# A change to a kernel

A Trainium2 kernel in Tile. Each change is traced through the code before it is run; then its result is given, and at the end why.

## The inputs

From the reference program:

~~~python
D_MODEL = 2048
BATCH = 1
SEQ = 512
DEPTH = 2
N_MIXERS = 2
N_RET_LAYERS = (DEPTH + 1) // 2
N_MLA_LAYERS = DEPTH // 2
EPS = 1e-6
ROPE_BASE = 10000.0
BLOCK = 128
RET_HEADS = 8
RET_DK = D_MODEL // RET_HEADS
RET_DV = 2 * RET_DK
RET_WIDTH = RET_HEADS * RET_DV
RET_QK = RET_HEADS * RET_DK
RET_IN = 2 * RET_QK + 2 * RET_WIDTH
MLA_HEADS = 16
MLA_NOPE = 128
MLA_ROPE = 64
MLA_V = 128
MLA_Q_RANK = 512
MLA_KV_RANK = 512
MLA_WIDTH = MLA_HEADS * MLA_V
MLA_IN = MLA_Q_RANK + MLA_KV_RANK + MLA_ROPE + MLA_WIDTH
kernel_name = "hybrid_retention_mla_adaln"
_drawn_inputs = setup_inputs
def setup_inputs(seed: int = 0) -> dict:
    key = jax.random.key(seed)
    ks = jax.random.split(key, 18)
    def w(k, shape, fan_in, gain=1.0):
        return jax.random.normal(k, shape, jnp.float32) * (gain * fan_in ** -0.5)
    def gain(k, shape):
        return 1.0 + 0.05 * jax.random.normal(k, shape, jnp.float32)
    x = jax.random.normal(ks[0], (BATCH, SEQ, D_MODEL), jnp.float32)
    c = jax.random.normal(ks[1], (BATCH, D_MODEL), jnp.float32)
    start = jax.random.randint(ks[2], (BATCH, 1), 0, 1024, dtype=jnp.int32)
    positions = start + jnp.arange(SEQ, dtype=jnp.int32)[None, :]
    return {
        "x": x,
        "c": c,
        "positions": positions,
        "ada_w": w(ks[3], (DEPTH, D_MODEL, 3 * D_MODEL), D_MODEL, 0.5),
        "ada_b": 0.01 * jax.random.normal(ks[4], (DEPTH, 3 * D_MODEL), jnp.float32),
        "norm_g": gain(ks[5], (DEPTH, D_MODEL)),
        "ret_w_in": w(ks[6], (N_RET_LAYERS, D_MODEL, RET_IN), D_MODEL),
        "ret_gn_g": gain(ks[7], (N_RET_LAYERS, RET_WIDTH)),
        "ret_w_out": w(ks[8], (N_RET_LAYERS, RET_WIDTH, D_MODEL), RET_WIDTH),
        "mla_w_in": w(ks[9], (N_MLA_LAYERS, D_MODEL, MLA_IN), D_MODEL),
        "mla_q_norm_g": gain(ks[10], (N_MLA_LAYERS, MLA_Q_RANK)),
        "mla_w_uq": w(ks[11], (N_MLA_LAYERS, MLA_Q_RANK, MLA_HEADS * (MLA_NOPE + MLA_ROPE)), MLA_Q_RANK),
        "mla_kv_norm_g": gain(ks[12], (N_MLA_LAYERS, MLA_KV_RANK)),
        "mla_w_ukv": w(ks[13], (N_MLA_LAYERS, MLA_KV_RANK, MLA_HEADS * (MLA_NOPE + MLA_V)), MLA_KV_RANK),
        "mla_w_out": w(ks[14], (N_MLA_LAYERS, MLA_WIDTH, D_MODEL), MLA_WIDTH),
        "final_norm_g": gain(ks[15], (D_MODEL,)),
    }
def setup_inputs(seed=0):
    import zlib
    import numpy as np
    out = dict(_drawn_inputs(seed))
    spreads = {}
    factors = {'ada_b': 5.757,
     'norm_g': 2.897,
     'ret_gn_g': 5.685,
     'mla_q_norm_g': 8.0,
     'mla_kv_norm_g': 8.0}
    for name, (base, spread) in spreads.items():
        noise = np.random.default_rng([zlib.crc32(name.encode()), seed]).standard_normal(out[name].shape)
        drawn = base * np.exp(spread * noise) if base else spread * noise
        out[name] = jnp.asarray(drawn.astype(out[name].dtype))
    for name, factor in factors.items():
        out[name] = (out[name] * factor).astype(out[name].dtype)
    return out
~~~

## The kernel

This version passes the check below. Parts that the changes do not touch are left out, as marked.

~~~python
import math
from contextlib import ExitStack, contextmanager
import concourse.bass as bass
import concourse.tile as tile
from concourse import mybir
from concourse.masks import make_causal_mask, make_identity
from concourse._compat import with_exitstack
F32 = mybir.dt.float32
F32R = mybir.dt.float32r
I32 = mybir.dt.int32
AF = mybir.ActivationFunctionType
ALU = mybir.AluOpType
AX = mybir.AxisListType
P = 128
T = 512
NT = T // P
D = 2048
KD = D // P
EPS = 1e-6
RH = 8
MH = 16
# ... lines 22 to 62 left out
):
    nc = tc.nc
    PE, ACT, DVE, POOL = nc.tensor, nc.scalar, nc.vector, nc.gpsimd
    x = x[0]
    w_ret_in, w_ret_out = ret_w_in[0], ret_w_out[0]
    w_mla_in, w_uq, w_ukv, w_mla_out = mla_w_in[0], mla_w_uq[0], mla_w_ukv[0], mla_w_out[0]
    base = ctx.enter_context(tc.tile_pool(name="base", bufs=1))
    psum = ctx.enter_context(tc.tile_pool(name="psum", bufs=4, space=bass.MemoryType.PSUM))
    dram = ctx.enter_context(tc.tile_pool(name="dram", bufs=1, space=bass.MemoryType.DRAM))
# ... lines 72 to 75 left out
    sg2_d = dram.tile([D, T], F32, name="sg2_d")
    o2_d = dram.tile([D, T], F32, name="o2_d")
    c_d = dram.tile([1, D], F32, name="c_d")
    def big(name, dt=F32R):
        return base.tile([P, 2, T], dt, tag="big", bufs=16, name=name)
    def k4(name, dt=F32R):
        return base.tile([P, 2, T], dt, tag="k4", bufs=8, name=name)
    def k4b(name, dt=F32R):
        return base.tile([P, 2, T], dt, tag="k4b", bufs=4, name=name)
    def tmp(name, shape=(P, T)):
        return base.tile(list(shape), F32, tag="tmp", bufs=6, name=name)
    def acc(name):
        return psum.tile([P, T], F32, tag="acc", bufs=4, name=name)
    def aux(name):
        return psum.tile([P, T], F32, tag="aux", bufs=4, name=name)
    def small(name, n=1):
        return base.tile([P, n], F32, tag="small", bufs=24, name=name)
    ident = base.tile([P, P], F32, name="ident")
    make_identity(nc, ident)
    mask = base.tile([P, P], F32, name="mask")
    make_causal_mask(nc, mask, mask_val=-1e30)
# ... lines 97 to 103 left out
        DVE.tensor_scalar(out=v, in0=src, scalar1=mul, scalar2=EPS, op0=ALU.mult, op1=ALU.add)
        r = small(f"{name}_r", n)
        POOL.tensor_tensor(out=r, in0=v, in1=mhalf[:, :n], op=ALU.pow)
        return r
    def split(src, hi, lo):
        ACT.copy(hi, src)
        DVE.tensor_sub(lo, src, hi.bitcast(F32))
    def load_w(parts, a, b, name, later=None, where=None):
        raw = base.tile([P, a, b], F32, tag="raw", bufs=3, name=f"{name}_raw")
        for dst, src in parts:
            nc.sync.dma_start(dst(raw), src)
        where = where or (("whi", 3), ("wlo", 3))
        hi, lo = (
            base.tile([P, a, b], F32R, tag=tag, bufs=n, name=f"{name}_{p}") for p, (tag, n) in zip(("hi", "lo"), where)
        )
# ... lines 119 to 123 left out
    def rows(w, u, n, c0, cn):
        return w[u * n * P : (u + 1) * n * P, c0 : c0 + cn].rearrange("(k p) n -> p k n", p=P)
    def whole(raw):
        return raw
    def mm3(o, lhs, rhs, first, last, seeded=False):
        PE.matmul(o, lhs[0], rhs[0], start=first and not seeded, stop=False, skip_group_check=seeded)
        PE.matmul(o, lhs[0], rhs[1], start=False, stop=False, skip_group_check=seeded)
        return PE.matmul(o, lhs[1], rhs[0], start=False, stop=last, skip_group_check=seeded)
    def chunk(units, banks, lhs, rhs, evac, tail=1, order=None, seeded=False):
        nu, nb = len(units), len(banks)
        order = order or range(nb)
        def emit(w, kts, ki, b, first, last):
            mm3(banks[b], lhs(w, ki, kts[ki], b), rhs(w, ki, kts[ki], b), first, last, seeded)
        for ui, (load, kts) in enumerate(units[: nu - tail]):
            w = load()
            steps = [(ki, b) for ki in range(len(kts)) for b in order]
            if ui == 0:
                steps = [(ki, b) for b in order for ki in range(len(kts))]
            for ki, b in steps:
                emit(w, kts, ki, b, ui == 0 and ki == 0, False)
            yield
        ws = [(load(), kts) for load, kts in units[nu - tail :]]
        for b in range(nb):
            for ti, (w, kts) in enumerate(ws):
                for ki in range(len(kts)):
                    emit(w, kts, ki, b, nu == tail and ti == 0 and ki == 0, ti == tail - 1 and ki == len(kts) - 1)
            evac(b, banks[b])
        yield
    def run(gen, n=None, each=None):
        i = 0
        while n is None or i < n:
            if each is not None:
                each(i)
            if next(gen, StopIteration) is StopIteration:
                return
            i += 1
    def w_block(w, ki, b):
        return w[0][:, ki, b * P : (b + 1) * P], w[1][:, ki, b * P : (b + 1) * P]
    def w_row(w, ki):
        return w[0][:, ki, :], w[1][:, ki, :]
    def act_row(t):
        return t[:, 0, :], t[:, 1, :]
    def act_block(t, b):
        return t[:, 0, b * P : (b + 1) * P], t[:, 1, b * P : (b + 1) * P]
# ... lines 168 to 173 left out
    qn_c, kvn_c = vcol[:, 128:132], vcol[:, 132:136]
# ... lines 175 to 193 left out
        ACT.activation(hf, src, AF.Identity, bias=bi, scale=sc)
# ... lines 195 to 198 left out
        pos_i = base.tile([P, T], I32, tag="tmp", bufs=6, name=f"{name}_pi")
# ... lines 200 to 203 left out
        DVE.tensor_scalar(out=r, in0=r, scalar1=rt[:, col : col + 1], scalar2=None, op0=ALU.mult)
        magic = 1.5 * 2.0**23
        DVE.tensor_scalar(out=k, in0=r, scalar1=1.0 / (2 * math.pi), scalar2=magic, op0=ALU.mult, op1=ALU.add)
        DVE.tensor_scalar(out=k, in0=k, scalar1=-magic, scalar2=None, op0=ALU.add)
        yield
        DVE.tensor_scalar(out=kh, in0=k, scalar1=magic * 2048, scalar2=None, op0=ALU.add)
        DVE.tensor_scalar(out=kh, in0=kh, scalar1=-magic * 2048, scalar2=None, op0=ALU.add)
# ... lines 211 to 213 left out
        for _ in range(4):
# ... lines 215 to 221 left out
        DVE.tensor_scalar(out=r, in0=r, scalar1=lim, scalar2=-lim, op0=ALU.min, op1=ALU.max)
        DVE.scalar_tensor_tensor(out=k, in0=r, scalar=-1.0, in1=r, op0=ALU.mult, op1=ALU.max)
        yield
        ACT.activation(sin, r, AF.Sin)
        ACT.activation(cos, k, AF.Sin, bias=rt[:, 3:4], scale=-1.0)
# ... lines 227 to 229 left out
    def head_units(w, n_units, c0, cn, name, kn=2):
        return [
            (
                lambda u=u: load_w([(whole, rows(w, u, kn, c0, cn))], kn, cn, f"{name}_{u}"),
                [u * kn + i for i in range(kn)],
            )
            for u in range(n_units)
        ]
# ... lines 238 to 256 left out
        cn = 384 if kind == "g" else 512
        tags = (("k4b", 4), ("k4b", 4)) if kind == "g" else (("whi", 3), ("wlo", 3))
        raw = base.tile([P, 2, cn], F32, tag="raw", bufs=3, name=f"{kind}0_{u}_raw")
        c0 = {"v": 4096, "g": 8192}.get(kind)
        for dst, src in qk_parts(0, u) if kind == "qk" else [(whole, rows(w_ret_in, u, 2, c0, cn))]:
# ... lines 262 to 309 left out
        for late in (False, True):
# ... lines 311 to 313 left out
        lhs, rhs = first_sets[kind][1](loaded[kind, kt // 2], kt, b)
        passes = [(0, 0), (0, 1), (1, 0)]
        low = passes.pop(2 if kind == "v" else 1)
# ... lines 317 to 326 left out
    A_, V_, T_, S_ = (getattr(mybir.EngineType, e) for e in ("Activation", "DVE", "PE", "SP"))
    @contextmanager
    def behind(*engines):
        with ExitStack() as stack:
            for e in engines:
                ins = next((i for i in reversed(nc.cur_bb.bb.instructions) if i.engine == e), None)
                if ins is not None:
                    stack.enter_context(tc.issue_after(ins))
            yield
    def queued(fn, *args):
        with behind(A_, V_, T_, S_):
            return fn(*args)
# ... lines 339 to 359 left out
    for j, ps in enumerate(c_ps):
# ... lines 361 to 377 left out
        diags.append(l0p.tile([P, P], F32, tag="diag", bufs=4, name=f"x_diag{t}"))
        DVE.tensor_scalar(out=diags[t], in0=ident, scalar1=norm[t], scalar2=None, op0=ALU.mult)
# ... lines 380 to 392 left out
    def transpose(kt):
        ps = aux(f"xT_ps_{kt}")
        for t in range(NT):
            PE.matmul(
                ps[:, t * P : (t + 1) * P],
                xs[t][kt // 8][:, (kt % 8) // 4, (kt % 4) * P : (kt % 4 + 1) * P],
                diags[t], start=True, stop=True,
            )
        return lambda: ACT.copy(xT[kt // 2][:, kt % 2, :], ps)
    for kt in range(6):
        queued(queued(transpose, kt))
    def load_unit(u):
        here, there = ("qk", "v") if u % 2 == 0 else ("v", "qk")
# ... lines 406 to 411 left out
    late = {}
    def prepare_ahead(u, first=None):
        here, there = ("qk", "v") if u % 2 == 0 else ("v", "qk")
        low = queued(prepares[here, u])
# ... lines 416 to 420 left out
        low = queued(make_first, 2 * u)
        queued(sum_mod, 2 * u + 1, 0)
        queued(low)
        low = queued(prepares["g", u])
        late[u] = queued(prepares[there, u])
# ... lines 426 to 428 left out
        low = queued(make_first, 2 * u + 1)
# ... lines 430 to 435 left out
    low = queued(make_first, 0)
    queued(sum_mod, 1, 0)
    queued(low)
    lows = [queued(prepares[kind, 0]) for kind in ("g", "qk")]
    for low in lows:
# ... lines 441 to 447 left out
    low = queued(make_first, 1)
# ... lines 449 to 454 left out
    low = prepare_behind(1)
# ... lines 456 to 458 left out
        here, there = ("qk", "v") if u % 2 == 0 else ("v", "qk")
# ... lines 460 to 468 left out
        for kt in (2 * u, 2 * u + 1):
            queued(products, here, kt)
        for kt in ahead[:1]:
            queued(queued(transpose, kt))
        for kt in (2 * u, 2 * u + 1):
# ... lines 474 to 488 left out
        for kt in ahead[1:]:
# ... lines 490 to 494 left out
    def keep_rows(ps, dst_d, r0, name, func=AF.Identity, own=None):
# ... lines 496 to 499 left out
    def sums_tile(n, more):
        shape = [P, 2, 2, H]
        if n < 8:
            return base.tile(shape, F32R, tag="k4", bufs=8, name=f"sums_{n}")
        if n < 12:
            return base.tile(shape, F32R, tag="k4b", bufs=4, name=f"sums_{n}")
# ... lines 506 to 508 left out
        for f, kt in ((e, 2 * u), (o, 2 * u + 1)):
# ... lines 510 to 526 left out
    class Step:
        def __init__(self, load=None, prepare=None, multiply=None, follow=None, rows=0, sums=None):
            self.units = [(load, prepare)] if load else []
            self.multiply, self.follow = multiply, follow or (lambda: None)
            self.rows, self.sums = rows, sums
            self.beside = {"load": [], "form": [], "multiply": []}
    def plain_steps(nu, kn, parts, cn, name, take, n, lhs, rhs, evac, seeded=False, **kw):
        banks = {}
        def step(u):
            w = {}
            def load():
                w["raw"] = base.tile([P, kn, cn], F32, tag="raw", bufs=3, name=f"{name}_{u}_r")
                for dst, src in parts(u):
                    nc.sync.dma_start(dst(w["raw"]), src)
            def prepare():
                w["hl"] = [
                    base.tile([P, kn, cn], F32R, tag=tag, bufs=3, name=f"{name}_{u}_{tag[1]}") for tag in ("whi", "wlo")
                ]
                split(w["raw"], *w["hl"])
            def multiply():
# ... lines 547 to 552 left out
                for ki, b in order:
                    last = u == nu - 1 and ki == kn - 1
# ... lines 555 to 577 left out
    def seven_steps(h, block, form, raw_tile, part_tiles, finish, rows):
# ... lines 579 to 589 left out
        def step(second, u):
# ... lines 591 to 626 left out
            def multiply():
# ... lines 628 to 687 left out
    steps = plain_steps(
# ... lines 689 to 692 left out
    for h in range(1, RH):
        if h < 6:
            steps += plain_steps(
# ... lines 696 to 698 left out
                rows=lambda u, h=h: int(h > 1),
# ... lines 700 to 702 left out
    def later_modulation(pieces, silu_c, pool, buffers):
        n = 0
        for i, sect, part in pieces:
            name = f"mod_{i}_{sect}_{part}"
            mc = base.tile([P, 2, 8], F32, tag="mod_c", bufs=2, name=f"{name}_c")
            for b in range(8):
                for j in range(2):
# ... lines 710 to 716 left out
                    def add(aw=aw, j=j, b=b, mc=mc, what=(i, sect, part)):
                        DVE.scalar_tensor_tensor(
                            out=aw, in0=aw, scalar=1.0, in1=silu_c[j], op0=ALU.mult, op1=ALU.mult,
                            accum_out=mc[:, j, b : b + 1],
# ... lines 721 to 724 left out
    def use_modulation(i, sect, part, mc):
        both = small(f"mod_{i}_{sect}_{part}_s", 8)
# ... lines 727 to 755 left out
    def l1_tile(tag, bufs, name, shape=(P, T), dt=F32):
# ... lines 757 to 762 left out
    def rope_half(b1, b2, second, dst, name):
        cos, sin = rotary
        t1, t2 = (tmp(f"{name}_t{i}") for i in range(2))
# ... lines 766 to 769 left out
    def retention(h, own, own2=None):
        raws, sg, qk, v, s_hl, aside, ys, yn = {}, [], [], [], [], {}, [], []
# ... lines 772 to 785 left out
                sg.append(l1_tile("sg", 5, f"sg_{h}_{j}"))
                nc.sync.dma_start(sg[j], g_d[h * T + j * P : h * T + (j + 1) * P, :])
        def rope(n, j):
            dst = (own2 or own)(f"qk_{h}_{n}_{j}p")
            rope_half(raws[f"qk{n}0"], raws[f"qk{n}1"], j == 1, dst, f"rope_{h}_{n}_{j}")
            qk.append(dst)
        def scores():
            aside["s"] = []
            for m in range(NT):
                n = T - m * P
                ps = aux(f"s_{h}_{m}")
                for j in range(2):
                    q, k = qk[j], qk[2 + j]
                    mm3(ps[:, :n], act_block(k, m), (q[:, 0, m * P :], q[:, 1, m * P :]), j == 0, j == 1)
                aside["s"].append(ps)
        def decay_scores():
            for m, ps in enumerate(aside["s"]):
# ... lines 803 to 805 left out
                if m < 3:
                    dst = k4b(f"sT_{h}_{m}")
# ... lines 808 to 817 left out
        def values():
            for i in range(NT):
                ps = aux(f"y_{h}_{i}")
                for m in range(i + 1):
                    o = (i - m) * P
                    mm3(ps, (s_hl[m][0][:, o : o + P], s_hl[m][1][:, o : o + P]), act_row(v[m]), m == 0, m == i)
                ys.append(ps)
# ... lines 825 to 846 left out
        def transposes():
            aside["yT"] = []
            for j in range(4):
                ps = aux(f"yT_{h}_{j}")
                for i in range(NT):
                    PE.transpose(ps[:, i * P : (i + 1) * P], yn[i][:, j * P : (j + 1) * P], ident)
                aside["yT"].append(ps)
        def form_input():
            for j, ps in enumerate(aside["yT"]):
                if j % 2 == 0:
                    hi, lo = (big(f"o1_{p}{h}_{j}") for p in "hl")
# ... lines 858 to 886 left out
    def place(pieces, block, first):
# ... lines 888 to 894 left out
    for h in (6, 7):
        block += plain_steps(
            8, 2, qk_parts_of(h), 512, f"qk{h}", acc, 4,
            lambda w, ki, kt, b: w_block(w, ki, b), lambda w, ki, kt, b: act_row(hT[kt]),
            lambda b, ps, h=h: keep_rows(
                ps, qk_d, (4 * h + b) * P, f"qk{h}_st{b}",
                own=tmp,
# ... lines 902 to 911 left out
        kt = 4 * r + b
# ... lines 913 to 923 left out
        kt = 4 * r + b
        nc.sync.dma_start(o1_res[b, r], x_t[kt * P : (kt + 1) * P, :])
    def x1_out(r, b, half=None):
        kt = 4 * r + b
# ... lines 928 to 943 left out
    def o1_unit(n, r, u, kn, cn, where=(("whi", 3), ("wlo", 3))):
        w = []
        def load():
            w.append(base.tile([P, kn, cn], F32, tag="raw", bufs=3, name=f"o1_{n}_{r}_{u}_r"))
# ... lines 948 to 953 left out
    def o1_product(n, w, kt, ki, b, r, c0=0, cols=slice(0, T), last=False):
        a = [p[:, kt % 2, cols] for p in o1_in[n, kt // 2]]
        o = o1_banks[n, r, b][:, cols]
        first = n == 0 and kt == 0
# ... lines 958 to 962 left out
    def round_steps(n, r, done):
        res = []
        for u in range(NU1):
            w, unit = o1_unit(n, r, u, 2, T)
            step = Step()
            step.units = [unit]
            def multiply(u=u, w=w):
# ... lines 970 to 994 left out
        for r, after in zip(cols, [*cols[1:], None]):
# ... lines 996 to 999 left out
    def outs(r, blocks, half=None):
        late = None
        for b in blocks:
# ... lines 1003 to 1005 left out
            late = add
# ... lines 1007 to 1024 left out
        step.units = [[wide[0]], [wide[1]], [wide[2], wide[4]], [wide[3], wide[5]]][u]
# ... lines 1026 to 1043 left out
    def h2_pair(u, half):
        cols = slice(half * H, (half + 1) * H)
        sides = []
        for kt in (2 * u, 2 * u + 1):
# ... lines 1048 to 1054 left out
            hi, lo = (h2[kt][:, a, cols] for a in range(2))
            ACT.activation(hi, t, AF.Identity, bias=b_col[1][:, kt : kt + 1])
            sides.append((kt, t, hi, lo))
        def lows():
# ... lines 1059 to 1063 left out
    def h2_pairs(*which):
        late = None
        for u, half in which:
            lows = h2_pair(u, half)
            if late is not None:
                late()
            late = lows
# ... lines 1071 to 1082 left out
    def tail2():
# ... lines 1084 to 1092 left out
        lows = queued(h2_pair, 0, 0)
# ... lines 1094 to 1096 left out
    def tail3():
        tail_block(0, 0, 1)
        queued(out_behind, 0, 0, 1)
        lows = queued(h2_pair, 1, 0)
# ... lines 1101 to 1144 left out
    rotary2, kr = [], {}
    def l2_tile(tag, bufs, name, shape=(P, T), dt=F32):
        return pools["l2"].tile(list(shape), dt, tag=tag, bufs=bufs, name=name)
    def g2_steps(gi, **kw):
        def evac(b, ps):
            sgs = l2_tile("sg", 3, f"sgs_{gi}_{b}")
            ACT.activation(sgs, ps, AF.Silu)
            r0 = (gi * 4 + b) * P
            POOL.dma_start(sg2_d[r0 : r0 + P, :], sgs)
# ... lines 1154 to 1158 left out
    def ga_half(u, th):
# ... lines 1160 to 1163 left out
        hi, lo = ga[u].w["hl"]
# ... lines 1165 to 1172 left out
    def kr_load():
        kr["raw"] = base.tile([P, KD, 64], F32, tag="raw", bufs=3, name="kr_raw")
        nc.sync.dma_start(kr["raw"], w_mla_in[:, 1024:1088].rearrange("(k p) n -> p k n", p=P))
    def kr_prepare():
        kr["w"] = [base.tile([P, 8, 2, 64], F32R, tag="k4b", bufs=4, name=f"kr_w{i}") for i in range(2)]
# ... lines 1178 to 1187 left out
    def kr_sum():
        other, kr["sum"] = tmp("kr_other"), l2_tile("o2", 2, "kr_sum")
        for i in range(2):
            ACT.copy(other[64 * i : 64 * i + 64, :], kr["ps"][64 - 64 * i : 128 - 64 * i, :])
        DVE.tensor_add(kr["sum"], kr["ps"], other)
    def rope_quads(ps, t1, name):
        sw = tmp(f"{name}_sw")
        for qd in range(4):
            ACT.copy(sw[32 * qd : 32 * qd + 32, :], ps[32 * (qd ^ 1) : 32 * (qd ^ 1) + 32, :])
        DVE.tensor_mul(t1, ps, rotary2[0])
        DVE.tensor_mul(sw, sw, rotary2[1])
        DVE.tensor_add(t1, t1, sw)
        return t1
    def kr_rope():
        kr["f"] = rope_quads(kr["sum"], l2_tile("o2", 2, "kr_f"), "kr")
# ... lines 1203 to 1210 left out
    front = [Step() for _ in range(3)]
    steps[-1].units = ga[0].units
    front[0].units = ga[1].units
    front[1].units = ga[2].units
    front[0].multiply = front0
    front[1].multiply = lambda: (ga_half(2, 0), ga_half(0, 1), queued(h2_pairs, (3, 0), (3, 1), (4, 0)))
    front[2].multiply = lambda: (ga_half(1, 1), ga_half(2, 1), queued(h2_pairs, (4, 1), (5, 0), (5, 1)))
    steps += front + ga[3:]
    ga[3].beside["form"].append(lambda: h2_pairs((6, 0), (6, 1)))
    ga[4].beside["form"].append(lambda: h2_pairs((7, 0), (7, 1)))
    ga[6].units.append((kr_load, kr_prepare))
    ga[6].beside["multiply"].append(kr_products)
    ga[7].beside["form"].append(kr_sum)
    g1 = g2_steps(1)
    g1[0].beside["form"].append(kr_rope)
    steps += g1
    def staged2(name):
        f = [l2_tile("pp", 5, f"{name}{i}", (P, 2, H)) for i in range(2)]
        return f
    def more2(shape, name):
        return l2_tile("pt", 4, name, shape, F32R)
    for u, step in enumerate((ga[5], ga[7], g1[0], g1[2], g1[3], g1[5], g1[6], g1[7])):
        step.beside["form"].append(lambda u=u: form_sums(u, h2, sums2, staged2, more2))
    latent = {}
    def latent_rows(x_, s_, y_, m4, m5):
        for n, tag, bufs in (("q", "pp", 5), ("kv", "sg", 3)):
            latent[n] = [l2_tile(*(("pp", 5) if n == "q" or t == 3 else ("sg", 3)), f"{n}_{t}") for t in range(NT)]
        for n, ps in (("q", x_), ("kv", s_)):
            for b in range(2):
                ACT.copy(latent[n][b], ps[b])
# ... lines 1241 to 1247 stand in the diff
        latent[n, "r"] = rsqrt(ss, NT, 1.0 / 512, f"{n}_r")
    def latent_scale(n):
        for t in range(NT):
            r, v = latent[n, "r"][:, t : t + 1], latent[n][t]
            if t % 2:
                ACT.activation(v, v, AF.Identity, scale=r)
            else:
                DVE.tensor_scalar(out=v, in0=v, scalar1=r, scalar2=None, op0=ALU.mult)
    def latent_transposes(n):
        latent[n, "ps"] = []
        for j in range(4):
            ps = aux(f"{n}T_{j}")
            for t in range(NT):
                PE.transpose(ps[:, t * P : (t + 1) * P], latent[n][t][:, j * P : (j + 1) * P], ident)
            latent[n, "ps"].append(ps)
    def latent_parts(n, g_c):
        latent[n, "T"] = []
        for j, ps in enumerate(latent[n, "ps"]):
            dst = k4(f"{n}T_{j}")
            ACT.activation(dst[:, 0, :], ps, AF.Identity, scale=g_c[:, j : j + 1])
            DVE.scalar_tensor_tensor(
                out=dst[:, 1, :], in0=ps, scalar=g_c[:, j : j + 1], in1=dst[:, 0, :].bitcast(F32),
                op0=ALU.mult, op1=ALU.subtract,
            )
            latent[n, "T"].append(dst)
    wc = w_mla_in[:, 0:1024].rearrange("k (j n) -> k j n", j=2)
    turns2 = turns(
        ((lambda: pools["l2"], "bw", 2), (lambda: base, "raw", 3)),
        ((lambda: pools["l2"], ("bm", "bm"), 2), *3 * ((lambda: base, ("whi", "wlo"), 3),)),
    )
    steps += seven_steps(
        "c", lambda kt, j: wc[kt * P : (kt + 1) * P, j, :], lambda n, u, b: form(h2, sums2, n, u, b), *turns2,
# ... lines 1280 to 1291 stand in the diff
        while "l1" not in pools:
            yield None
        l1p = pools["l1"]
        yield from later_modulation([(1, 1, n) for n in range(2)], load_c(l1p, "odd1", 2), l1p, [("odd0", 2)])
        while "l2" not in pools:
            yield None
        yield from later_modulation(
            [(1, 2, n) for n in range(2)], load_c(base, "k4b", 4), pools["l2"], [("bw", 2), ("pt", 4), ("pt", 4)]
        )
    later = all_rows()
    loads = [load for step in steps for load, _ in step.units]
    fetched = []
    def prepare_for(i):
        units = steps[i].units if i < len(steps) else ()
        with behind(V_, A_):
            for _, prepare in units:
                prepare()
        return len(units)
    with behind(S_):
        for load in loads[:3]:
            load()
    n_loaded = 3
    n_prepared = prepare_for(0)
    for b in range(4):
        queued(keep_rows, qk0[b], qk_d, b * P, f"qk0_st{b}", AF.Identity, in_turn(b))
    for b in range(3):
        queued(keep_rows, g0[b], g_d, b * P, f"g0_st{b}", AF.Silu, tmp)
    for i, step in enumerate(steps):
# ... lines 1320 to 1327 left out
        with behind(S_):
            while n_loaded < min(n_prepared + 3, len(loads)):
                loads[n_loaded]()
                n_loaded += 1
            if i in (n_p, n_l2):
                pool, tables, n0 = (pools["l1"], rotary, 0) if i == n_p else (pools["l2"], rotary2, 2)
                for n, name in enumerate(("cos", "sin")):
# ... lines 1335 to 1338 left out
        n_prepared += prepare_for(i + 1)
        with behind(V_, A_):
            for form_ in step.beside["form"]:
                form_()
        with behind(T_):
            step.multiply()
        with behind(T_):
            for multiply in step.beside["multiply"]:
                multiply()
        with behind(V_, A_):
            for add in fetched:
                add()
            fetched = []
            if step.sums is not None:
                form_sums(step.sums, hT, sums1, staged1, more1)
        if i + 1 < len(steps):
            for _ in range(steps[i + 1].rows):
                with behind(S_):
                    fetched += [f for f in (next(later, None),) if f is not None]
        with behind(V_, A_, T_):
            step.follow()
    for adds in (fetched, later):
# ... lines 1361 to 1497 stand in the diff
            nc.sync.dma_start(o2_in[u], o2_d[u * 2 * P : (u + 1) * 2 * P, :].rearrange("(k p) n -> p k n", p=P))
        hi, lo = k4b(f"o2_h{r}_{u}"), k4b(f"o2_l{r}_{u}")
        split(o2_in[u], hi, lo)
        return hi, lo
    o2_split = {}
    def o2_unit(r, u, kn, cn, where=None):
        wt = load_w([(whole, rows(w_mla_out, u, kn, r * T, cn))], kn, cn, f"o2_w{r}_{u}", where=where)
        k = r, u * kn // 2
        if k not in o2_split:
            o2_split[k] = o2_parts(*k)
        return wt, o2_split[k]
    def o2_moving(w, kt, cols=slice(0, T)):
        return tuple(a[:, kt % 2, cols] for a in w[1])
    def o2_out(kt, ps, half=None):
        cols = slice(0, T) if half is None else slice(half * H, (half + 1) * H)
        if kt not in o2_res:
            tag, bufs = ("sg", 3) if kt >= 13 else ("pp", 5)
            o2_res[kt] = l2p.tile([P, T], F32, tag=tag, bufs=bufs, name=f"o2_xr{kt}")
            nc.sync.dma_start(o2_res[kt], x1_d[kt * P : (kt + 1) * P, :])
        v = x2[kt // 2][:, kt % 2, cols]
        DVE.scalar_tensor_tensor(
            out=v, in0=ps[:, cols], scalar=gate_c[1][:, kt : kt + 1], in1=o2_res[kt][:, cols],
            op0=ALU.mult, op1=ALU.add,
# ... lines 1521 to 1523 left out
        else:
            sq = tmp(f"x2_sq{kt}_{half}")[:, cols]
            ACT.activation(sq, v, AF.Square)
            DVE.tensor_add(ss2[:, cols], ss2[:, cols], sq)
        ACT.activation(v, v, AF.Identity, scale=final_c[:, kt : kt + 1])
    for r in range(2):
        run(
            chunk(
                [(lambda u=u: o2_unit(r, u, 2, T), [2 * u, 2 * u + 1]) for u in range(KD // 2)],
                [(acc, aux)[r](f"o2_{r}_{b}") for b in range(4)],
                lambda w, ki, kt, b: w_block(w[0], ki, b), lambda w, ki, kt, b: o2_moving(w, kt),
# ... lines 1535 to 1538 left out
    banks2 = [(acc, aux)[b // 4](f"o2_2_{b}") for b in range(8)]
    ends = []
    def o2_product(u, w, b, cols=slice(0, T)):
        for i, j in ((0, 0), (0, 1), (1, 0)):
            PE.matmul(
# ... lines 1544 to 1612 left out
~~~

## The check

Each version is built for the chip and then run in the instruction-level simulator with its race detector on. The run must end, and the outputs must be finite and agree with the reference within bounds. A version can fail by a data race, a semaphore race, a deadlock, NaN or inf, wrong values, a read of memory that it has not written, or a refusal by the build. The simulator fills memory that was never written with NaN and refuses most reads of bytes that still belong to an earlier tile. Tile gives a tile its slot at its first write; tiles of one tag take their slots in the order in which the code first writes them, while other ready work may be reordered; a deadlock over slots is found when the kernel is built.

## Change 1, to the kernel above

~~~diff
--- before.py
+++ after.py
@@ -1241,7 +1241,10 @@
         for b in range(2):
             DVE.tensor_add(latent["q"][2 + b], m4[b], y_[b])
             DVE.tensor_add(latent["kv"][2 + b], m5[b], y_[b])
+    qn_s = base.tile([P, NT], F32, name="qn_s")
     def latent_norm(n):
+        if n == "q":
+            DVE.tensor_scalar(out=qn_s, in0=qn_c, scalar1=192.0**-0.5, scalar2=None, op0=ALU.mult)
         ss = small(f"ss_{n}", NT)
         for t in range(NT):
             ACT.activation(tmp(f"{n}_sq{t}"), latent[n][t], AF.Square, accum_out=ss[:, t : t + 1])
@@ -1280,12 +1283,220 @@
         latent_rows, lambda second, u: 0,
     )
     g23 = g2_steps(2, rows=lambda u: 2) + g2_steps(3, rows=lambda u: 2)
-    for i, n, g_c in ((0, "q", qn_c), (1, "kv", kvn_c)):
+    for i, n, g_c in ((0, "q", qn_s), (1, "kv", kvn_c)):
         g23[i].beside["form"].append(lambda n=n: latent_norm(n))
         g23[i + 1].beside["form"].append(lambda n=n: latent_scale(n))
         g23[2 + 2 * i].beside["multiply"].append(lambda n=n: latent_transposes(n))
         g23[3 + 2 * i].beside["form"].append(lambda n=n, g_c=g_c: latent_parts(n, g_c))
     steps += g23
+    NPR = MH // 2
+    heads2, krope = {}, []
+    def rope_swap(ps, name):
+        sw = tmp(f"{name}_sw")
+        for qd in range(4):
+            ACT.copy(sw[32 * qd : 32 * qd + 32, :], ps[32 * (qd ^ 1) : 32 * (qd ^ 1) + 32, :])
+        return sw
+    def rope_turn(ps, sw, name):
+        t1 = tmp(f"{name}_t1")
+        DVE.tensor_mul(t1, ps, rotary2[0])
+        DVE.tensor_mul(sw, sw, rotary2[1])
+        DVE.tensor_add(t1, t1, sw)
+        return t1
+    def rope_highs(t1, dst):
+        for s in range(2):
+            own = slice(64 * s, 64 * s + 64)
+            ACT.copy(dst[own, s, :], t1[own, :])
+    def rope_lows(t1, dst):
+        for s in range(2):
+            own, other = (slice(64 * (s ^ j), 64 * (s ^ j) + 64) for j in range(2))
+            DVE.tensor_sub(dst[other, s, :], t1[own, :], dst[own, s, :].bitcast(F32))
+    unit_raw, unit_parts = {}, {}
+    def unit_load(kind, pr, u):
+        cn = 384 if kind == "uq" else 512
+        raw = unit_raw[kind, pr, u] = base.tile([P, 2, cn], F32, tag="raw", bufs=3, name=f"{kind}_{pr}_{u}_r")
+        w = w_uq if kind == "uq" else w_ukv
+        nc.sync.dma_start(raw, rows(w, u, 2, pr * cn, cn))
+    def unit_prepare(kind, pr, u):
+        raw = unit_raw.pop((kind, pr, u))
+        cn, tags = (384, (("whi", 3), ("wlo", 3))) if kind == "uq" else (512, 2 * (("k4b", 4),))
+        hi, lo = unit_parts[kind, pr, u] = [
+            base.tile([P, 2, cn], F32R, tag=t, bufs=n, name=f"{kind}_{pr}_{u}_{i}") for i, (t, n) in enumerate(tags)
+        ]
+        if kind == "ukv":
+            split(raw, hi, lo)
+            return
+        r4 = raw.rearrange("p k (s n) -> p k s n", s=2)
+        for o0, n, i0 in ((256, 64, 128), (0, 128, 0)):
+            split(
+                r4[:, :, :, i0 : i0 + n],
+                *(a[:, :, o0 : o0 + 2 * n].rearrange("p k (s n) -> p k s n", s=2) for a in (hi, lo)),
+            )
+    def unit(kind, pr, u):
+        return lambda: unit_load(kind, pr, u), lambda: unit_prepare(kind, pr, u)
+    unit_order = [(kind, pr, u) for pr in range(1, NPR) for kind in ("uq", "ukv") for u in range(2)]
+    unit_state = [0, 0]
+    def units_ahead():
+        with behind(S_):
+            while unit_state[0] < min(unit_state[1] + 3, len(unit_order)):
+                unit_load(*unit_order[unit_state[0]])
+                unit_state[0] += 1
+    def next_unit(kind):
+        if unit_state[1] < len(unit_order) and unit_order[unit_state[1]][0] == kind:
+            queued(unit_prepare, *unit_order[unit_state[1]])
+            unit_state[1] += 1
+            units_ahead()
+    def uq_products(pr, b):
+        ps = heads2[pr]["uq", b] = acc(f"uq_{pr}_{b}")
+        for kt in range(4):
+            mm3(ps, w_block(unit_parts["uq", pr, kt // 2], kt % 2, b), act_row(latent["q", "T"][kt]), kt == 0, kt == 3)
+    def uk_products(pr, b):
+        ps = heads2[pr]["uk", b] = acc(f"uk_{pr}_{b}")
+        for kt in range(4):
+            w = tuple(a[:, kt % 2, b * 256 : b * 256 + P] for a in unit_parts["ukv", pr, kt // 2])
+            mm3(ps, w, act_row(latent["kv", "T"][kt]), kt == 0, kt == 3)
+    def uv_products(pr, j):
+        ps = heads2[pr]["uv", j] = acc(f"uv_{pr}_{j}")
+        for t in (2 * j, 2 * j + 1):
+            for kt in range(4):
+                w = tuple(
+                    a[:, kt % 2].rearrange("p (s n) -> p s n", s=2)[:, :, 128:256] for a in unit_parts["ukv", pr, kt // 2]
+                )
+                o = ps[:, (t % 2) * 256 : (t % 2 + 1) * 256]
+                mm3(o, act_block(latent["kv", "T"][kt], t), w, kt == 0, kt == 3)
+    def part_pair(pr, key, b):
+        dst = heads2[pr][key, b, "T"] = big(f"{key}T_{pr}_{b}")
+        split(heads2[pr][key, b], dst[:, 0, :], dst[:, 1, :])
+    def part_values(pr, j):
+        v = base.tile([P, 2, 2, 256], F32R, tag="big", bufs=16, name=f"v2_{pr}_{j}")
+        heads2[pr]["v", j] = v
+        split(heads2[pr]["uv", j].rearrange("p (t n) -> p t n", t=2), v[:, :, 0, :], v[:, :, 1, :])
+    def attend(h):
+        pr, s = h // 2, h % 2
+        own = heads2[pr]
+        ps, p_, nb, pt, side = [], [], [], [], {}
+        def scores(i):
+            n = (i + 1) * P
+            ps.append(aux(f"a_{h}_{i}"))
+            qn, kn, qr = own["uq", s, "T"], own["uk", s, "T"], own["qr"]
+            mm3(ps[i][:, :n], act_block(qn, i), (kn[:, 0, :n], kn[:, 1, :n]), True, False)
+            for a in range(2):
+                PE.matmul(ps[i][:, :n], qr[:, s, i * P : n], krope[0][:, a, :n], start=False, stop=a == 1)
+        def exps(i):
+            n = (i + 1) * P
+            if i == 0:
+                side["sm"] = small(f"sm_{h}", NT)
+                if s == 0:
+                    p_.extend(l2_tile("pp", 5, f"p_{h}_{j}") for j in range(NT))
+                else:
+                    both = [l2_tile("bm", 2, f"p_{h}_{j}", (P, 2, T)) for j in range(2)]
+                    p_.extend(both[j // 2][:, j % 2, :] for j in range(NT))
+            DVE.tensor_add(ps[i][:, i * P : n], ps[i][:, i * P : n], mask)
+            nb.append(small(f"nb_{h}_{i}"))
+            DVE.tensor_reduce(out=nb[i], in_=ps[i][:, :n], axis=AX.X, op=ALU.max, negate=True)
+            ACT.activation(p_[i][:, :n], ps[i][:, :n], AF.Exp, bias=nb[i], accum_out=side["sm"][:, i : i + 1])
+        def normalise():
+            rs = small(f"rs_{h}", NT)
+            DVE.reciprocal(rs, side["sm"])
+            for i in range(NT):
+                v, r = p_[i][:, : (i + 1) * P], rs[:, i : i + 1]
+                if s == 0:
+                    ACT.activation(v, v, AF.Identity, scale=r)
+                else:
+                    DVE.tensor_scalar(out=v, in0=v, scalar1=r, scalar2=None, op0=ALU.mult)
+        place = [(0, 0), (1, 0), (2, 0), (1, 384)]
+        def transposes():
+            side["pT"] = [aux(f"pT_{h}_{j}") for j in range(3)]
+            for j, ms in ((0, (0,)), (1, (1, 3)), (2, (2,))):
+                for m in ms:
+                    for i in range(m, NT):
+                        o = place[m][1] + (i - m) * P
+                        PE.transpose(side["pT"][j][:, o : o + P], p_[i][:, m * P : (m + 1) * P], ident)
+        def split_pt(j):
+            w = 256 if j == 2 else 512
+            pt.append(l2_tile("pt", 4, f"pt_{h}_{j}", (P, 2, T), F32R))
+            split(side["pT"][j][:, :w], pt[j][:, 0, :w], pt[j][:, 1, :w])
+        def load_gate():
+            side["sg"] = l2_tile("sg", 3, f"sg2_{h}")
+            nc.sync.dma_start(side["sg"], sg2_d[h * P : (h + 1) * P, :])
+        def values():
+            po = side["o"] = aux(f"o_{h}")
+            for m in range(NT):
+                j, o = place[m]
+                w = T - m * P
+                mm3(
+                    po[:, m * P :], tuple(own["v", m // 2][:, m % 2, a, s * P : (s + 1) * P] for a in range(2)),
+                    (pt[j][:, 0, o : o + w], pt[j][:, 1, o : o + w]), m == 0, m == NT - 1,
+                )
+        def result():
+            o2 = l2_tile("o2", 2, f"o2_{h}")
+            DVE.tensor_mul(o2, side["o"], side["sg"])
+            POOL.dma_start(o2_d[h * P : (h + 1) * P, :], o2)
+        return scores, exps, normalise, transposes, split_pt, load_gate, values, result
+    def attention_step(pr):
+        nx = pr + 1
+        here = [attend(2 * pr + s) for s in range(2)] if pr >= 0 else ()
+        both = heads2[nx] = {}
+        units_ahead()
+        if here:
+            (sc0, ex0, no0, tr0, sp0, lg0, va0, re0), (sc1, ex1, no1, tr1, sp1, lg1, va1, re1) = here
+            queued(lg0)
+            queued(lg1)
+            for i in range(NT):
+                queued(sc0, i)
+            for i in range(NT):
+                queued(ex0, i)
+            next_unit("ukv")
+            queued(no0)
+        queued(uq_products, nx, 2)
+        if here:
+            for i in range(NT):
+                queued(sc1, i)
+            for i in range(NT):
+                queued(ex1, i)
+            next_unit("ukv")
+        for b in range(2):
+            queued(uq_products, nx, b)
+        if here:
+            queued(no1)
+        sw = queued(rope_swap, both["uq", 2], f"qr_{nx}")
+        queued(part_pair, nx, "uq", 0)
+        t1 = queued(rope_turn, both["uq", 2], sw, f"qr_{nx}")
+        queued(part_pair, nx, "uq", 1)
+        if here:
+            queued(tr0)
+            for j in range(3):
+                queued(sp0, j)
+        both["qr"] = big(f"qr_{nx}")
+        queued(rope_highs, t1, both["qr"])
+        queued(rope_lows, t1, both["qr"])
+        for b in range(2):
+            queued(uk_products, nx, b)
+            queued(part_pair, nx, "uk", b)
+        next_unit("uq")
+        if here:
+            queued(va0)
+            queued(re0)
+            queued(tr1)
+            queued(sp1, 0)
+        next_unit("uq")
+        if here:
+            for j in (1, 2):
+                queued(sp1, j)
+        for j in range(2):
+            queued(uv_products, nx, j)
+            queued(part_values, nx, j)
+        if here:
+            queued(va1)
+            queued(re1)
+    def krope_parts():
+        krope.append(big("kr"))
+        split(kr["f"], krope[0][:, 0, :], krope[0][:, 1, :])
+    first = Step(multiply=lambda: (queued(krope_parts), attention_step(-1)))
+    first.units = [unit("ukv", 0, u) for u in range(2)]
+    steps[-1].units += [unit("uq", 0, u) for u in range(2)]
+    steps.append(first)
+    for pr in range(NPR - 1):
+        steps.append(Step(multiply=lambda pr=pr: attention_step(pr)))
     def all_rows():
         pieces = [(i, s_, n) for i, s_ in ((0, 2), (1, 0)) for n in range(2)]
         yield from later_modulation(pieces, load_c(lpp, "bm", 2), lpp, [("bw", 2)])
@@ -1361,137 +1572,31 @@
         for add in adds:
             add()
     l2p = pools["l2"]
-    cqT, ckvT = latent["q", "T"], latent["kv", "T"]
-    krope = big("kr")
-    split(kr["f"], krope[:, 0, :], krope[:, 1, :])
-    def rope_queries(ps, dst, name):
-        t1 = rope_quads(ps, tmp(f"{name}_t1"), name)
-        for s in range(2):
-            own, other = (slice(64 * (s ^ j), 64 * (s ^ j) + 64) for j in range(2))
-            ACT.copy(dst[own, s, :], t1[own, :])
-            DVE.tensor_sub(dst[other, s, :], t1[own, :], dst[own, s, :].bitcast(F32))
-    scale = 192.0**-0.5
-    def attention(h, qn, qr, kn, v, s):
-        pn = []
+    last = [attend(2 * NPR - 2 + s) for s in range(2)]
+    def scored(pieces):
+        scores, exps, normalise = pieces[:3]
+        pieces[5]()
         for i in range(NT):
-            n = (i + 1) * P
-            ps = aux(f"a_{h}_{i}")
-            mm3(ps[:, :n], act_block(qn, i), (kn[:, 0, :n], kn[:, 1, :n]), True, False)
-            for a in range(2):
-                PE.matmul(ps[:, :n], qr[:, s, i * P : n], krope[:, a, :n], start=False, stop=a == 1)
-            DVE.tensor_add(ps[:, i * P : n], ps[:, i * P : n], mask)
-            mx = small(f"mx_{h}_{i}")
-            DVE.tensor_reduce(out=mx, in_=ps[:, :n], axis=AX.X, op=ALU.max)
-            nb = small(f"nb_{h}_{i}")
-            DVE.tensor_scalar(out=nb, in0=mx, scalar1=-scale, scalar2=None, op0=ALU.mult)
-            p_ = l2p.tile([P, T], F32, tag="pp", bufs=5, name=f"p_{h}_{i}")
-            sm = small(f"sm_{h}_{i}")
-            ACT.activation(p_[:, :n], ps[:, :n], AF.Exp, bias=nb, scale=scale, accum_out=sm)
-            rs = small(f"rs_{h}_{i}")
-            DVE.reciprocal(rs, sm)
-            DVE.tensor_scalar(out=p_[:, :n], in0=p_[:, :n], scalar1=rs, scalar2=None, op0=ALU.mult)
-            pn.append(p_)
-        yield
-        ptb = [aux(f"pT_{h}_{j}") for j in range(3)]
-        place = [(0, 0), (1, 0), (2, 0), (1, 384)]
-        pt = [l2p.tile([P, 2, T], F32R, tag="pt", bufs=4, name=f"pt_{h}_{j}") for j in range(3)]
-        for j, ms in ((0, (0,)), (1, (1, 3)), (2, (2,))):
-            for m in ms:
-                for i in range(m, NT):
-                    o = place[m][1] + (i - m) * P
-                    PE.transpose(ptb[j][:, o : o + P], pn[i][:, m * P : (m + 1) * P], ident)
-            w = 256 if j == 2 else 512
-            split(ptb[j][:, :w], pt[j][:, 0, :w], pt[j][:, 1, :w])
-        yield
-        po = aux(f"o_{h}")
-        for m in range(NT):
-            j, o = place[m]
-            w = T - m * P
-            mm3(
-                po[:, m * P :],
-                tuple(v[m // 2][:, m % 2, a, s * P : (s + 1) * P] for a in range(2)),
-                (pt[j][:, 0, o : o + w], pt[j][:, 1, o : o + w]),
-                m == 0, m == NT - 1,
-            )
-        sg = l2p.tile([P, T], F32, tag="sg", bufs=3, name=f"sg2_{h}")
-        nc.sync.dma_start(sg, sg2_d[h * P : (h + 1) * P, :])
-        o2 = l2p.tile([P, T], F32, tag="o2", bufs=2, name=f"o2_{h}")
-        DVE.tensor_mul(o2, po, sg)
-        POOL.dma_start(o2_d[h * P : (h + 1) * P, :], o2)
-        yield
-    def pair_tiles(pr):
-        qn = [big(f"qn_{pr}_{s}") for s in range(2)]
-        qr = big(f"qr_{pr}")
-        kn = [big(f"kn_{pr}_{s}") for s in range(2)]
-        v = [base.tile([P, 2, 2, 256], F32R, tag="big", bufs=16, name=f"v2_{pr}_{j}") for j in range(2)]
-        return qn, qr, kn, v
-    def uq_chunk(pr, qn, qr):
-        def unit(u):
-            raw = base.tile([P, 2, 384], F32, tag="raw", bufs=3, name=f"uq_raw{pr}_{u}")
-            nc.sync.dma_start(raw, rows(w_uq, u, 2, pr * 384, 384))
-            hi = base.tile([P, 2, 384], F32R, tag="whi", bufs=3, name=f"uq_hi{pr}_{u}")
-            lo = base.tile([P, 2, 384], F32R, tag="wlo", bufs=3, name=f"uq_lo{pr}_{u}")
-            r4 = raw.rearrange("p k (s n) -> p k s n", s=2)
-            for o0, n, i0 in ((0, 128, 0), (256, 64, 128)):
-                split(
-                    r4[:, :, :, i0 : i0 + n],
-                    *(a[:, :, o0 : o0 + 2 * n].rearrange("p k (s n) -> p k s n", s=2) for a in (hi, lo)),
-                )
-            return hi, lo
-        def evac(b, ps):
-            if b < 2:
-                split(ps, qn[b][:, 0, :], qn[b][:, 1, :])
-            else:
-                rope_queries(ps, qr, f"qr_{pr}")
-        return chunk(
-            [(lambda u=u: unit(u), [2 * u, 2 * u + 1]) for u in range(2)], [acc(f"uq_{pr}_{b}") for b in range(3)],
-            lambda w, ki, kt, b: w_block(w, ki, b), lambda w, ki, kt, b: act_row(cqT[kt]), evac,
-        )
-    def ukv_chunk(pr, kn, v):
-        kb = [acc(f"uk_{pr}_{b}") for b in range(2)]
-        vb = [acc(f"uv_{pr}_{b}") for b in range(2)]
-        outs = kb + [vb[t // 2][:, (t % 2) * 256 : (t % 2 + 1) * 256] for t in range(NT)]
-        def lhs(w, ki, kt, b):
-            if b < 2:
-                return tuple(a[:, ki, b * 256 : b * 256 + P] for a in w)
-            return act_block(ckvT[kt], b - 2)
-        def rhs(w, ki, kt, b):
-            if b < 2:
-                return act_row(ckvT[kt])
-            return tuple(a[:, ki].rearrange("p (s n) -> p s n", s=2)[:, :, 128:256] for a in w)
-        def evac(b, ps):
-            if b < 2:
-                split(ps, kn[b][:, 0, :], kn[b][:, 1, :])
-            elif b % 2 == 1:
-                j = (b - 2) // 2
-                split(vb[j].rearrange("p (t n) -> p t n", t=2), v[j][:, :, 0, :], v[j][:, :, 1, :])
-        return chunk(head_units(w_ukv, 2, pr * 512, 512, f"ukv_{pr}"), outs, lhs, rhs, evac, tail=2)
-    pairs = []
-    tiles_ = pair_tiles(0)
-    run(uq_chunk(0, *tiles_[:2]))
-    run(ukv_chunk(0, *tiles_[2:]))
-    for pr in range(MH // 2):
-        qn, qr, kn, v = tiles_
-        a0, a1 = (attention(2 * pr + s, qn[s], qr, kn[s], v, s) for s in range(2))
-        next(a0)
-        if pr + 1 < MH // 2:
-            tiles_ = pair_tiles(pr + 1)
-            uq = uq_chunk(pr + 1, *tiles_[:2])
-            run(uq, 1)
-            next(a1)
-            next(a0)
-            run(uq)
-            next(a0)
-            next(a1)
-            run(ukv_chunk(pr + 1, *tiles_[2:]))
-            next(a1)
-    l2_hooks = {0: (a1,), 1: (a0,), 2: (a0, a1), 3: (a1,)}
+            scores(i)
+            exps(i)
+        normalise()
+    def transposed(pieces):
+        pieces[3]()
+        for j in range(3):
+            pieces[4](j)
+    def valued(pieces):
+        pieces[6]()
+        pieces[7]()
+    scored(last[0])
+    l2_hooks = {
+        0: lambda: scored(last[1]), 1: lambda: transposed(last[0]),
+        2: lambda: (valued(last[0]), transposed(last[1])), 3: lambda: valued(last[1]),
+    }
     x2 = [k4(f"x2_{j}", F32) for j in range(KD // 2)]
     ss2 = l2p.tile([P, T], F32, tag="o2", bufs=2, name="x2_ss")
     o2_in, o2_res = {}, {}
     def o2_hooks(i):
-        for gen in l2_hooks.get(i, ()):
-            next(gen, None)
+        l2_hooks.get(i, lambda: None)()
     def o2_parts(r, u):
         if u not in o2_in:
             o2_in[u] = big(f"o2_in{u}", F32)
~~~

### Trace

1. The hunks, in order.
   - Hunk 1: a new tile `qn_s` [P, 4] F32 in `base`, written by DVE in `latent_norm("q")`.
   - Hunk 2a: `latent_parts` for q takes `qn_s` in place of `qn_c`.
   - Hunk 2b: pair units. `uq` parts use `whi`/`wlo` (3 slots each). `ukv` parts now use `k4b` (4 slots). Raw tiles use `raw` (3).
   - Hunk 2c: `attend` and `attention_step`. PSUM tags `acc` (4) and `aux` (4); SBUF tags `big`, `small`, `pp`, `bm`, `pt`, `sg`, `o2`, `tmp`.
   - Hunk 2d: `steps[-1].units += [unit("uq", 0, u) ...]`, a step `first` with the two `ukv` units of pair 0, and 7 more steps.
   - Hunk 3: the old generators go; the last pair is run by `scored`, `transposed` and `valued`, all but the first `scored` from `l2_hooks`.

2. Scale. `qn_s` is `qn_c` times 192**-0.5, and it scales both `dst[:, 0, :]` and the low part. Does the rope part of q get it too? The `uq` products of all three blocks read `latent["q","T"]`, so nope and rope queries both carry it once. The scores come out scaled, `nb` is the negated maximum, and `Exp` uses bias `nb` with no scale. This equals the old exp(scale·s − scale·max), the mask of -1e30 still giving 0. `latent_norm("q")` runs at `g23[0]` and `latent_parts` at `g23[3]`, so `qn_s` is written first. The tile adds 16 bytes of data per partition. Closed.

3. PSUM in `attention_step`. The `acc` tiles are first written in the order uq2, uq0, uq1, uk0, uk1, uv0, uv1. The fifth, uk1, needs one of the first four banks to come free, uv0 a second and uv1 a third. uq2's last reader is `rope_turn`, queued earlier; uq0 is read by `part_pair(nx,"uq",0)`, and uq1 by `part_pair(nx,"uq",1)`, also earlier. For `aux`, `sc1` follows all of `ex0`, `tr0` follows `ex1`, `va0` follows `sp0`, and `tr1` follows these. Each bank's readers precede the next writer in code order. Closed.

4. `big`: 7 tiles a pair, two pairs plus `kr`, is 15 of 16. A third pair reuses tiles whose last reads were in the previous step, at the latest in its `va1`. `qr` is covered: for s=0 partitions 0–63 come from `rope_highs` and 64–127 from `rope_lows`; s=1 is the mirror image. Closed.

5. `whi`/`wlo` at the hand-over. During `g23[14]`, `prepare_for` makes the parts of three units: `g23[15]`'s own, uq0 and uq1. With `g23[14]`'s own parts that is four tiles in three slots, and `g23[14]`'s matmuls are traced after the preparation. Is that a cycle? The fourth tile waits for matmuls of `g23[14]`, which are only `behind(T_)` and read parts already prepared. PE can advance while ACT and DVE wait. No cycle is visible here.

6. `raw` at the hand-over. At `g23[14]`, loads go to `n_prepared + 3`, covering those three units. At `g23[15]` they go on to both `ukv` units, after the earlier raws were split. Closed.

7. `k4b` at the hand-over. At `g23[15]`, `n_prepared += prepare_for(i + 1)` prepares the units of `first`: `unit_prepare("ukv", 0, 0)` and `("ukv", 0, 1)`. Each takes `2 * (("k4b", 4),)`, so hi and lo twice: four `k4b` tiles, all of the tag. Does anything else still hold a `k4b` slot? `all_rows` ends with `later_modulation([(1, 2, n) ...], load_c(base, "k4b", 4), pools["l2"], ...)`. Its `silu_c` lies in `k4b`, and every `add` reads it: `in1=silu_c[j]`. `silu_c` is indexed by j = 0, 1.

8. When is the last `add`? There are 2 pieces × 8 values of b × 2 of j, which is 32 rows, taking one row per `next(later, None)` as the `add` closure with `j=j, b=b` suggests (the yield itself is left out). The steps of `g23` have `rows=lambda u: 2`, 16 × 2 = 32 calls. The c steps pass a rows function that gives 0. Could the rows have begun well before `g23`? `sums_tile` puts sums 8 to 11 in all four `k4b` slots for the c steps, so the `silu_c` tiles fit the tag only once two of these are released. That agrees with a start at `g23[0]`'s rows.

9. The calls for `steps[i + 1].rows` are made at the end of step i. So `g23[0]`'s two come at the last c step, and `g23[15]`'s two at `g23[14]`: rows 31 and 32. They go into `fetched`, and their `add()` runs in the next trip, `g23[15]`, in `for add in fetched: add()`. In that trip the order is loads, `prepare_for(i + 1)`, forms, multiply, then the adds. The adds that last read `silu_c` are thus traced after the `ukv` preparation.

10. Can the adds run first anyway? Both blocks are under `with behind(V_, A_):`. The adds are DVE instructions, and `behind` places them after the last DVE instruction already traced. `g23[15]` has no form attached by the printed lines: the last is `g23[3 + 2 * 1]`, that is `g23[5]`. The last DVE instruction is therefore the `tensor_sub` in the split of `ukv_0_1`, or something later still behind it.

11. Slots by hand, with `silu_c` in two of four. `ukv_0_0` hi and lo take the two free slots. `ukv_0_1` hi is first written by `ACT.copy(hi, src)` and must wait for a `silu_c` release. The release needs the row-31 and row-32 adds. Those are behind the `tensor_sub` of `ukv_0_1`, which reads `hi`. So the copy waits for the adds and the adds wait for the copy. Even a single `silu_c` tile suffices: 1 + 4 exceeds 4.

12. Is there an escape through the other `ukv` tiles? `ukv_0_0` is read by `uk_products` and `uv_products` in `first`, which also need `ukv_0_1` (`kt // 2` = 1) and come later. They free nothing in time. The old code had no such meeting: its `ukv` parts were in `whi`/`wlo`, and pair 0 came after the drain `for adds in (fetched, later)`. If rows were still left over in `later`, the drain would now come after all attention steps, so the hold would be longer.

13. Remaining places. In `attention_step` the later `ukv` units come through `next_unit("ukv")`, after the previous pair's `uv_products`, so four slots do then suffice. `bm` holds two tiles for s=1, last read by `tr1` before the next `ex1`. `pt` has four slots against three tiles a head; the second head's needs follow `va0`. `o2_d` and `sg2_d` keep the same rows. No further fault is found.

14. Weighing. The arithmetic and the PSUM order hold. The first fault met is at build: the four new `k4b` tiles of pair 0 are asked for ahead of the last reads of `silu_c` in the same tag, with ACT/DVE order forced by `behind`. The row yield and the body of `load_c` are left out, which leaves some doubt. The forecast is a deadlock over slots.

Verdict before the run: it deadlocks (chance of passing: 17 in 100).

### Result

The version deadlocked.

~~~text
DeadlockException: Deadlock detected!
Tile ukv_0_1_0_14321 (needed by I-14323, InstTensorCopy from kernel.py::109) is waiting for a slot of tag 'k4b' of pool 'base' (bufs=4); all of that tag's slots are held by c_k4b0_13613, c_k4b1_13614, ukv_0_0_0_14317, ukv_0_0_1_14318.
Tile uq_0_2_14375 (needed by I-14376, InstMatmult from kernel.py::129) is waiting for a slot of tag 'acc' of pool 'psum' (bufs=4); all of that tag's slots are held by g2_3_0_14051, g2_3_1_14052, g2_3_2_14053, g2_3_3_14054.
Tile ukv_1_0_r_14373 (needed by I-14374, InstDMACopy from kernel.py::1318) is waiting for a slot of tag 'raw' of pool 'base' (bufs=3); all of that tag's slots are held by ukv_0_1_r_14315, uq_1_0_r_14369, uq_1_1_r_14371.
If the tiles on a line above must be live at the same time, raise bufs= for their tag or give some of them another tag.
  line 1713, in kernel: with _tile.TileContext(nc) as tc:
~~~

## Trying a fix

Step 11 found it: `ukv_0_1_0` lacks its `k4b` slot while `c_k4b0`, `c_k4b1` and both `ukv_0_0` parts hold all four. The `acc` and `raw` lines likely follow. Pair 0's `ukv` split must follow the last `silu_c` adds, yet precede `units_ahead`.

~~~diff
--- before.py
+++ after.py
@@ -1492,6 +1492,13 @@
         krope.append(big("kr"))
         split(kr["f"], krope[0][:, 0, :], krope[0][:, 1, :])
-    first = Step(multiply=lambda: (queued(krope_parts), attention_step(-1)))
-    first.units = [unit("ukv", 0, u) for u in range(2)]
+    def open_pairs():
+        for add in later:
+            add()
+        for u in range(2):
+            queued(unit_prepare, "ukv", 0, u)
+        queued(krope_parts)
+        attention_step(-1)
+    first = Step(multiply=open_pairs)
+    first.units = [(lambda u=u: unit_load("ukv", 0, u), lambda: None) for u in range(2)]
     steps[-1].units += [unit("uq", 0, u) for u in range(2)]
     steps.append(first)
~~~

The adds of `g23[15]` now precede the `ukv` split, and draining `later` there covers any leftover row, so both `silu_c` slots can be released. The loads keep their order, and both raws are split before `units_ahead` asks for three more. No tile is added. The main risk is a second fault in the attention steps, in slots or pool space, that this deadlock hid; the printed orders show none. Chance of passing: 75 in 100.

The patched version passed the check.

The run confirms that moving pair 0's `ukv` splits behind the adds, together with the drain of `later`, ends the deadlock for the check; it was not run on a chip. "Pair 0's `ukv` split must follow" is too wide: unit 0 already had its slots, so only unit 1 had to wait. "Yet precede `units_ahead`" is stricter than the printed code asks: a `raw` load may wait for a split that is traced later, since the split does not wait for SP. On that side the splits had only to precede the products that read them. Both splits give up their place a trip ahead. Draining `later` covers rows that the left-out yields might leave over; no run tested the patch without it.

## Why change 1 failed

A tile that waits for a slot needs the last reader of one of the holders to finish, and `behind(V_, A_)` forces the last readers of the two `silu_c` tiles behind the waiting unit's own DVE instruction. The other two holders, the parts of `ukv_0_0`, are read by products that need the waiting unit as well. The rule, slots plus forced issue order, comes from the code and the message. In the earlier passing kernel the `ukv` parts lay in `whi`/`wlo`, and pair 0 came after the drain.

On a chip. The build stops while the instructions are being ordered, so no program exists and nothing reaches a chip.

The trace in hindsight. Step 11 decided it, on steps 7 to 10. Step 8 rested on left-out lines: the yield per row and the body of `load_c`. The message settles that two c tiles sit in `k4b`. Step 12's doubt, rows left over until the drain, stays open, because the patched version drains `later` before the splits. No second fault showed in the patched version.

To carry over. When a change moves prepared tiles into a tag that another stream uses, list that tag's holders in the trip where the preparation is traced. Where they and the new tiles outnumber the slots, check whether the holders' last readers wait for the new tiles' own instructions, by forced issue order on one engine or through data.
